# A change to a kernel

A Trainium2 kernel in Tile for eight cores. Each change is traced through the code before it is run; then its result is given, and at the end why.

## The inputs

From the reference program:

~~~python
D_MODEL = 1024
BATCH = 1
SEQ = 256
DEPTH = 2
PLE_DIM = 256
HEAD_DIM = 64
DIFF_HEADS = 4
DIFF_QK = 2 * HEAD_DIM
DIFF_V = 2 * HEAD_DIM
FOX_HEADS = 4
FOX_DIM = HEAD_DIM
RET_HEADS = 4
RET_DIM = HEAD_DIM
WA = DIFF_HEADS * DIFF_V
WB = FOX_HEADS * FOX_DIM
WC = RET_HEADS * RET_DIM
MIX_WIDTH = WA + WB + WC
IN_SIZES = (DIFF_HEADS * DIFF_QK, DIFF_HEADS * DIFF_QK, WA, WB, WB, WB, FOX_HEADS, WC, WC, WC, WC)
IN_COLS = sum(IN_SIZES)
Q_BLOCK = 128
RET_CHUNK = 128
RET_THETA = 10000.0
D_FF_DENSE = 2816
N_EXPERTS = 8
TOP_K = 2
D_FF_EXPERT = 3584
N_DENSE = (DEPTH + 1) // 2
N_MOE = DEPTH // 2
EPS = 1e-6
NEG_INF = -1e30
kernel_name = "hymba_diff_fox_retnet_moe_trunk"
_drawn_inputs = setup_float32
def setup_float32(seed: int = 0) -> dict:
    key = jax.random.key(0)
    ks = jax.random.split(key, 26)
    f32 = jnp.float32
    def nrm(k, shape, scale):
        return jax.random.normal(k, shape, f32) * scale
    def gain(k, shape):
        return 1.0 + 0.05 * jax.random.normal(k, shape, f32)
    return {
        "x": nrm(ks[0], (BATCH, SEQ, D_MODEL), 1.0),
        "p": nrm(ks[1], (DEPTH, BATCH, SEQ, PLE_DIM), 1.0),
        "norm_mix": gain(ks[2], (DEPTH, D_MODEL)),
        "w_in": nrm(ks[3], (DEPTH, D_MODEL, IN_COLS), D_MODEL ** -0.5),
        "b_forget": 3.0 + 0.5 * jax.random.normal(ks[4], (DEPTH, FOX_HEADS), f32),
        "lambda_q1": nrm(ks[5], (DEPTH, HEAD_DIM), 0.1),
        "lambda_k1": nrm(ks[6], (DEPTH, HEAD_DIM), 0.1),
        "lambda_q2": nrm(ks[7], (DEPTH, HEAD_DIM), 0.1),
        "lambda_k2": nrm(ks[8], (DEPTH, HEAD_DIM), 0.1),
        "diff_subln": gain(ks[9], (DEPTH, DIFF_V)),
        "ret_gn": gain(ks[10], (DEPTH, WC)),
        "w_out": nrm(ks[11], (DEPTH, MIX_WIDTH, D_MODEL), MIX_WIDTH ** -0.5),
        "norm_ffn": gain(ks[12], (DEPTH, D_MODEL)),
        "dense_w_gate": nrm(ks[13], (N_DENSE, D_MODEL, D_FF_DENSE), D_MODEL ** -0.5),
        "dense_w_up": nrm(ks[14], (N_DENSE, D_MODEL, D_FF_DENSE), D_MODEL ** -0.5),
        "dense_w_down": nrm(ks[15], (N_DENSE, D_FF_DENSE, D_MODEL), D_FF_DENSE ** -0.5),
        "router": nrm(ks[16], (N_MOE, D_MODEL, N_EXPERTS), D_MODEL ** -0.5),
        "moe_w_gate": nrm(ks[17], (N_MOE, N_EXPERTS, D_MODEL, D_FF_EXPERT), D_MODEL ** -0.5),
        "moe_w_up": nrm(ks[18], (N_MOE, N_EXPERTS, D_MODEL, D_FF_EXPERT), D_MODEL ** -0.5),
        "moe_w_down": nrm(ks[19], (N_MOE, N_EXPERTS, D_FF_EXPERT, D_MODEL), D_FF_EXPERT ** -0.5),
        "ple_norm": gain(ks[20], (DEPTH, D_MODEL)),
        "ple_gate": nrm(ks[21], (DEPTH, D_MODEL, D_MODEL), D_MODEL ** -0.5),
        "ple_proj": nrm(ks[22], (DEPTH, PLE_DIM, D_MODEL), PLE_DIM ** -0.5),
        "final_norm": gain(ks[23], (D_MODEL,)),
    }
def setup_float32(seed=0):
    import zlib
    import numpy as np
    out = dict(_drawn_inputs(seed))
    spreads = {}
    factors = {'ple_norm': 4.411}
    for name, (base, spread) in spreads.items():
        noise = np.random.default_rng([zlib.crc32(name.encode()), seed]).standard_normal(out[name].shape)
        drawn = base * np.exp(spread * noise) if base else spread * noise
        out[name] = __import__('jax').numpy.asarray(drawn.astype(out[name].dtype))
    for name, factor in factors.items():
        out[name] = (out[name] * factor).astype(out[name].dtype)
    return out
def setup_inputs():
    return {k: jnp.asarray(v).astype(jnp.bfloat16) for k, v in setup_float32(0).items()}
~~~

## The kernel

This version passes the check below. Parts that the changes do not touch are left out, as marked.

~~~python
import math
import numpy as np
import ml_dtypes
from concourse import mybir
import concourse.bass as bass
C8 = ("core_a", "core_b", "hbm")
G8 = [list(range(8))]
AF = mybir.ActivationFunctionType
OP = mybir.AluOpType
AX = mybir.AxisListType
bf = mybir.dt.bfloat16
f32 = mybir.dt.float32
EPS = 1e-6
def input_shard_spec():
    return {
        "dense_w_gate": (None, None, C8),
        "dense_w_up": (None, None, C8),
        "dense_w_down": (None, C8, None),
        "moe_w_gate": (None, C8, None, None),
        "moe_w_up": (None, C8, None, None),
        "moe_w_down": (None, C8, None, None),
    }
CI, CTRI, CONE, CR, CIOTA = 0, 128, 256, 384, 512
NA = 768
CD, CCK, CSK, CCQ, CSQ = 0, 256, 512, 768, 896
CM, CS1 = 1024, 1280
NB = 1536
def _tables():
    i = np.arange(128)
    A = np.zeros((128, NA), np.float32)
    A[:, CI:CI + 128] = np.eye(128)
    A[:, CTRI:CTRI + 128] = (i[:, None] <= i[None, :])
    A[:, CONE:CONE + 128] = 1.0
    for j in range(32):
        A[64 + j + 32, CR + 64 + j] = -1.0
        A[64 + j, CR + 64 + j + 32] = 1.0
    A[:, CIOTA:CIOTA + 256] = np.arange(1, 257)[None, :]
    B = np.zeros((8, 128, NB), np.float32)
    half = 32
    inv = 10000.0 ** (-np.arange(half, dtype=np.float64) / half)
    ang = np.arange(256)[None, :] * inv[:, None]
    cos, sin = np.cos(ang), np.sin(ang)
    ck = np.ones((128, 256)); ck[64:96] = cos; ck[96:128] = cos
    sk = np.zeros((128, 256)); sk[64:96] = sin; sk[96:128] = sin
    cq = ck.copy(); cq[:64] = 0.125
    k = np.arange(256)
    for c in range(8):
        h, s = c // 2, c % 2
        q = s * 128 + i
        for t32 in range(32):
            B[c, t32, CS1 + (t32 // 16) * 128 + c * 16 + t32 % 16] = 1.0
        B[c, :, CM:CM + 256] = np.where(k[None, :] <= q[:, None], 0.0, -1e30)
        lg = math.log1p(-2.0 ** (-5.0 - h))
        for kt in range(2):
            kk = kt * 128 + i
            d = q[None, :] - kk[:, None]
            B[c, :, CD + kt * 128:CD + kt * 128 + 128] = np.where(d >= 0, np.exp(np.maximum(d, 0) * lg), 0.0) * 0.125
        B[c, :, CCK:CCK + 256] = ck
        B[c, :, CSK:CSK + 256] = sk
        B[c, :, CCQ:CCQ + 128] = cq[:, s * 128:s * 128 + 128]
        B[c, :, CSQ:CSQ + 128] = sk[:, s * 128:s * 128 + 128]
    return A.astype(ml_dtypes.bfloat16), B.astype(ml_dtypes.bfloat16)
QD, KD, VV, FF, QF, KF, GG, NW = 0, 128, 256, 512, 516, 644, 772, 836
def kernel(tc, ins, outs):
    nc = tc.nc
    out = outs[0]
    V, S, P, T, Y = nc.vector, nc.scalar, nc.gpsimd, nc.tensor, nc.sync
    tabA, tabB = _tables()
    dA = nc.inline_tensor(tabA, name="tabA")
    dB = nc.inline_tensor(tabB, name="tabB")
    S.preload_act_table_set("natural_log_exp_and_others")
    pid = Y.partition_id()
    hid = nc.s_assert_within(Y.snap(pid >> 1), 0, 3, skip_runtime_bounds_check_because="pid is below 8")
    sid = pid
    ppid = T.partition_id()
    psid = nc.s_assert_within(T.snap(ppid & 1), 0, 1, skip_runtime_bounds_check_because="one bit")
    with tc.sbuf_pool(name="wt", bufs=1) as wp, tc.sbuf_pool(name="cn", bufs=1) as cp, \
            tc.sbuf_pool(name="ac", bufs=1) as ap, tc.psum_pool(name="ps", bufs=8) as pp, \
            tc.manual_schedule(engines={mybir.EngineType.PE, mybir.EngineType.Activation}):
        def ps(shape=(128, 512), dt=f32, name="ps"):
            return pp.tile(list(shape), dt, tag="ps", name=name)
        wz = cp.tile([128, 512], bf, name="wz")
        V.memset(wz[:], 0.0)
        def warm(n):
            sc = ps(name="sc")
            for _ in range(n):
                T.matmul(sc[:], wz[:, 0:128], wz[:], start=True, stop=True)
        warm(9)
        gate = [None]
        def load(dst, src):
            d = Y.dma_start(out=dst, in_=src)
            if gate[0] is not None:
                tc.add_manual_dep(d.ins, gate[0].ins.name, mybir.DependencyInfo(
                    mybir.DependencyClass.Sync, mybir.DependencyReason.DATA), reason="load window")
            return d
        x = ap.tile([128, 2, 1024], bf, name="x", tag="big")
        for t in range(2):
            load(x[:, t], ins["x"][0, t * 128:(t + 1) * 128, :])
        cA = cp.tile([128, NA], bf, name="cA")
        load(cA[:, 0:128], dA[:, 0:128])
        ident, tri, ones = cA[:, CI:CI + 128], cA[:, CTRI:CTRI + 128], cA[:, CONE:CONE + 128]
        trione = cA[:, CTRI:CTRI + 256]
        grow = cp.tile([64, 128], bf, name="grow")
        V.memset(grow[:], 1.0)
        load(grow[0:16, :], ins["norm_mix"][:, :].rearrange("l (m p) -> (l m) p", p=128))
        def load_win(l, part=3):
            if part & 1:
                win[l] = wp.tile([128, 8, NW], bf, name=f"win{l}", tag="win")
            w = win[l]
            src = ins["w_in"][l].rearrange("(k p) f -> p k f", p=128)
            sf = src[:, :, 1536:3080].rearrange("p k (j c) -> p k j c", c=772)
            def fr(o, b):
                for j in range(2):
                    load(w[:, :, o + 64 * j:o + 64 * j + 64], sf[:, :, j, bass.ds(hid * 64 + b, 64)])
            if part & 1:
                fr(KF, 256)
                fr(QF, 0)
                load(w[:, :, FF:FF + 1], src[:, :, bass.ds(hid + 2304, 1)])
                for o, b in ((KD, 512), (QD, 0)):
                    load(w[:, :, o:o + 128], src[:, :, bass.ds(hid * 128 + b, 128)])
            if part & 2:
                load(w[:, :, GG:GG + 64], src[:, :, bass.ds(hid * 64 + 3076, 64)])
                load(w[:, :, VV:VV + 128], src[:, :, bass.ds(hid * 128 + 1024, 128)])
                fr(VV + 128, 512)
        def load_wo(l):
            w = wp.tile([128, 2, 1024], bf, name=f"wo{l}", tag="wo")
            load(w[:, 0, :], ins["w_out"][l, bass.ds(hid * 128, 128), :])
            load(w[0:64, 1, :], ins["w_out"][l, bass.ds(hid * 64 + 512, 64), :])
            load(w[64:128, 1, :], ins["w_out"][l, bass.ds(hid * 64 + 768, 64), :])
            return w
        def load_ple(l, part=3):
            g = []
            for q in range(2):
                if part >> q & 1:
                    t = wp.tile([128, 4, 1024], bf, name=f"pg{l}{q}", tag="mw", bufs=NMW)
                    load(t[:], ins["ple_gate"][l, 512 * q:512 * q + 512, :].rearrange("(k p) f -> p k f", p=128))
                    g.append(t)
            return g
        def load_pp(l):
            pr = wp.tile([128, 2, 1024], bf, name=f"pj{l}", tag="pj")
            load(pr[:], ins["ple_proj"][l].rearrange("(k p) f -> p k f", p=128))
            po = ap.tile([32, 256], bf, name=f"po{l}", tag="po")
            for s in range(2):
                load(po[s * 16:s * 16 + 16, :], ins["p"][l, 0, bass.ds(pid * 16 + s * 128, 16), :])
            return pr, po
        win = [None, None]
        load_win(0)
        load(cA[:, 128:NA], dA[:, 128:NA])
        cB = cp.tile([128, NB], bf, name="cB")
        load(cB[:], dB[bass.ds(pid, 1), :, :].rearrange("o p f -> (o p) f"))
        bfg = cp.tile([128, 2], bf, name="bfg")
        load(bfg[:], ins["b_forget"][:, bass.ds(hid, 1)].rearrange("l o -> (l o)").partition_broadcast(128))
        NMW = 14
        dg = wp.tile([128, 8, 352], bf, name="dg", tag="mw", bufs=NMW)
        du = wp.tile([128, 8, 352], bf, name="du", tag="mw", bufs=NMW)
        dd = wp.tile([128, 3, 1024], bf, name="dd", tag="mw", bufs=NMW)
        load(dg[:], ins["dense_w_gate"][0].rearrange("(k p) f -> p k f", p=128))
        lamv = cp.tile([128, 4, 128], bf, name="lamv")
        for j, nm in enumerate(("lambda_q1", "lambda_k1", "lambda_q2", "lambda_k2")):
            load(lamv[:, j, :], ins[nm][:, :].rearrange("l d -> (l d)").partition_broadcast(128))
        load(du[:], ins["dense_w_up"][0].rearrange("(k p) f -> p k f", p=128))
        for r0, nm in ((16, "norm_ffn"), (32, "ple_norm")):
            load(grow[r0:r0 + 16, :], ins[nm][:, :].rearrange("l (m p) -> (l m) p", p=128))
        load(grow[48:56, :], ins["final_norm"][:].rearrange("(m p) -> m p", p=128))
        gvb = cp.tile([128, 2, 192], bf, name="gvb")
        for l in range(2):
            load(gvb[:, l, 0:128], ins["diff_subln"][l, :].partition_broadcast(128))
            load(gvb[:, l, 128:192], ins["ret_gn"][l, bass.ds(hid * 64, 64)].partition_broadcast(128))
        load(dd[:, 0:2, :], ins["dense_w_down"][0, 0:256, :].rearrange("(k p) f -> p k f", p=128))
        load(dd[0:96, 2, :], ins["dense_w_down"][0, 256:352, :])
        xo = ap.tile([32, 1024], bf, name="xo", tag="xo")
        for s in range(2):
            load(xo[s * 16:s * 16 + 16, :], ins["x"][0, bass.ds(pid * 16 + s * 128, 16), :])
        wo = [load_wo(0), None]
        rt = cp.tile([128, 8, 8], bf, name="rt")
        load(rt[:], ins["router"][0].rearrange("(k p) e -> p k e", p=128))
        pj = [load_pp(0), None]
        pg = [None, None]
        moew = {}
        def load_moe(kind, j, hf):
            if hf == 0:
                moew[kind, j] = wp.tile([128, 8, 512] if kind != "d" else [128, 4, 1024], bf, name=f"mw{kind}{j}", tag="mw", bufs=NMW)
            t = moew[kind, j]
            if kind == "d":
                src = ins["moe_w_down"][0, 0, j * 512:(j + 1) * 512, :].rearrange("(k p) f -> p k f", p=128)
                load(t[:, 2 * hf:2 * hf + 2], src[:, 2 * hf:2 * hf + 2])
            else:
                nm = "moe_w_gate" if kind == "g" else "moe_w_up"
                src = ins[nm][0, 0, :, j * 512:(j + 1) * 512].rearrange("(k p) f -> p k f", p=128)
                load(t[:, 4 * hf:4 * hf + 4], src[:, 4 * hf:4 * hf + 4])
        moeq = [(k, j, hf) for j in range(7) for k in ("g", "u", "d") for hf in range(2)]
        def prefetch(n):
            for _ in range(n):
                if moeq:
                    load_moe(*moeq.pop(0))
        prefetch(4)
        epsc = cp.tile([128, 1], f32, name="epsc")
        V.memset(epsc[:], EPS)
        gT = cp.tile([128, 56], f32, name="gT")
        def gains(lo, hi):
            gps = ps((128, 64), bf, "gps")
            T.transpose(gps[:, 0:hi], grow[0:hi, :], cA[0:hi, CI:CI + hi])
            V.tensor_copy(gT[:, lo:hi], gps[:, lo:hi])
        ss = ap.tile([128, 2], f32, name="ss", tag="ss")
        sr = ap.tile([128, 2, 2], f32, name="sr", tag="sr")
        srb = ap.tile([128, 2], bf, name="srb", tag="srb")
        dgr = ap.tile([128, 2, 2, 128], bf, name="dgr", tag="dgr")
        junk = ap.tile([128, 1024], bf, name="junk", tag="snd0")
        gains(0, 16)
        for t in range(2):
            u = slice(t, t + 1)
            if t == 0:
                S.activation(junk[:], x[:, t], AF.Square, scale=1.0 / 32, accum_out=ss[:, u])
            else:
                bs = ap.tile([128, 2, 6], f32, name="bs0", tag="bs0")
                mv = ap.tile([128, 2], f32, name="mv0", tag="mv0")
                for q in range(2):
                    V.bn_stats(bs[:, q], x[:, t, q * 512:q * 512 + 512])
                V.bn_aggr(mv[:], bs[:])
                V.scalar_tensor_tensor(ss[:, u], mv[:, 0:1], mv[:, 0:1], mv[:, 1:2], OP.mult, OP.add)
            S.activation(ss[:, u], ss[:, u], AF.Ln, bias=epsc[:])
            S.activation(ss[:, u], ss[:, u], AF.Exp, scale=-0.5)
            V.tensor_copy(srb[:, u], ss[:, u])
            V.tensor_copy(sr[:, 0, u], srb[:, u])
            V.tensor_tensor(sr[:, 1, u], ss[:, u], sr[:, 0, u], OP.subtract)
            for a in range(2):
                V.tensor_scalar(dgr[:, t, a], ident, sr[:, a, u], None, OP.mult)
        xnT0 = ap.tile([128, 2, 8, 2, 128], bf, name="xnT0", tag="xnT0")
        for mp in range(4):
# ... lines 230 to 238 left out
            for q in range(2):
                m = 2 * mp + q
                V.scalar_tensor_tensor(xnT0[:, 1, m], pt[:, q], gT[:, m:m + 1], xnT0[:, 0, m], OP.mult, OP.subtract)
        lam = []
        gvec = cp.tile([128, 2, 192], f32, name="gvec")
        def lambdas():
            for l in range(2):
                lam_init = 0.8 - 0.6 * math.exp(-0.3 * l)
                pr = ap.tile([128, 2, 64], f32, name="lpr", tag="lpr")
                sm = cp.tile([128, 2], f32, name=f"lsm{l}")
                for j in range(2):
                    P.tensor_tensor(pr[:, j], lamv[:, 2 * j, l * 64:l * 64 + 64], lamv[:, 2 * j + 1, l * 64:l * 64 + 64], OP.mult)
                V.tensor_reduce(sm[:], pr[:], AX.X, OP.add)
                S.activation(sm[:], sm[:], AF.Exp)
                nl = cp.tile([128, 1], f32, name=f"nlam{l}")
                V.tensor_tensor(nl[:], sm[:, 1:2], sm[:, 0:1], OP.subtract)
                V.tensor_scalar(nl[:], nl[:], -lam_init, None, OP.add)
                lam.append(nl)
                P.tensor_scalar(gvec[:, l, 0:128], gvb[:, l, 0:128], 1.0 - lam_init, None, OP.mult)
                P.tensor_copy(gvec[:, l, 128:192], gvb[:, l, 128:192])
        hT = cp.tile([128, 8, 32], f32, name="hT")
        def own_x():
            gains(16, 56)
            xops = ps((128, 8, 32), bf, "xops")
            for m in range(8):
                T.transpose(xops[:, m, :], xo[:, m * 128:(m + 1) * 128], cA[0:32, CI:CI + 32])
            V.tensor_copy(hT[:], xops[:])
        ppo = [None, None]
        def ple_pre(l):
            pr, po = pj[l]
            pt = ps((128, 2, 32), bf, "ppt")
            for k in range(2):
                T.transpose(pt[:, k, :], po[:, k * 128:(k + 1) * 128], cA[0:32, CI:CI + 32])
            pT = ap.tile([128, 2, 32], bf, name="pT", tag="pT")
            V.tensor_copy(pT[:], pt[:])
            pq = ps((128, 8, 32), f32, "pq")
            for m in range(8):
                for k in range(2):
                    T.matmul(pq[:, m, :], pr[:, k, m * 128:(m + 1) * 128], pT[:, k, :], start=(k == 0), stop=(k == 1))
            o = ap.tile([128, 8, 32], f32, name="ppo", tag="ppo")
            S.activation(o[:], pq[:], AF.Copy, scale=0.5)
            ppo[l] = o
        HV = (slice(0, 4), slice(4, 8))
        def gcol(gc, hf):
            return gT[:, gc + 4 * hf:gc + 4 * hf + 4].unsqueeze(2).to_broadcast([128, 4, 32])
        def bc4(r):
            return r[:].unsqueeze(1).to_broadcast([128, 4, 32])
        def halves(t):
            return [t[:, u] for u in HV]
        def norm_own(hp, gc, dst, nwarm=0):
            sq = ap.tile([128, 8, 32], bf, name="sq", tag="sq")
            hg = ap.tile([128, 8, 32], f32, name="hg", tag="hg")
            st = ps((128, 32), f32, "st")
            for hf in range(2):
                S.activation(sq[:, HV[hf]], hp[hf], AF.Square)
# ... lines 294 to 296 left out
            r = ap.tile([128, 32], f32, name="rstd", tag="rstd")
# ... lines 298 to 304 left out
        def open_window(trigger):
            with tc.high_priority():
                n = P.nop()
            tc.add_manual_dep(n.ins, trigger.ins.name, mybir.DependencyInfo(
                mybir.DependencyClass.NoSync, mybir.DependencyReason.DATA), reason="behind the send")
            gate[0] = n
        def exchange(srcs, dsts, **pat):
            with tc.collective(replica_groups=G8, shared_outs=list(dsts), sems=len(srcs)) as cc:
                inc = [cc.remote_dma_broadcast_einops(d, a, remote_sem=cc.sems[i], **pat) for i, (a, d) in enumerate(zip(srcs, dsts))]
                open_window(cc.last_trigger)
                for i, d in enumerate(dsts):
                    cc.wait_inc(cc.sems[i], inc[i], acquire=[d])
        def allgather(srcs, dsts):
            exchange(srcs, dsts, repeat="R p f -> S p R f")
        def alltoall(srcs, dsts):
            exchange(srcs, dsts, rearrange="R p S f -> S p R f")
        def residual(dst):
            h2 = ap.tile([128, 2, 256], bf, name="h2", tag="h2")
            hf_ = hT[:].rearrange("p m t -> p (m t)")
            V.tensor_copy(h2[:, 0], hf_)
            V.tensor_tensor(h2[:, 1], hf_, h2[:, 0], OP.subtract)
            for hf in range(2):
                for a in range(2):
                    T.matmul(dst[hf], ident, h2[:, a, hf * 128:hf * 128 + 128], start=(a == 0), stop=False)
        def mixer(l, rhs_all, rhs_own, lhs_tok):
            w = win[l]
            def acc(dst, terms):
                for i, (a, b) in enumerate(terms):
                    T.matmul(dst, a, b, start=(i == 0), stop=(i == len(terms) - 1))
# ... lines 334 to 336 left out
            fr = ap.tile([128, 384], bf, name="fr", tag="fr")
# ... lines 338 to 341 left out
            z = ap.tile([128, 2], f32, name="z", tag="z")
            az = ap.tile([128, 2], f32, name="az", tag="az")
# ... lines 344 to 349 left out
            zh = ap.tile([128, 2], bf, name="zh", tag="zh")
            zf = ap.tile([128, 2, 2], f32, name="zf", tag="zf")
# ... lines 352 to 354 left out
            nlb = ap.tile([128, 2, 2, 128], bf, name="nlb", tag="nlb")
# ... lines 356 to 361 left out
            dT = ap.tile([128, 384], bf, name="dT", tag="dT")
# ... lines 363 to 366 left out
            r1 = ap.tile([128, 384], f32, name="r1", tag="r1")
            r2 = ap.tile([128, 384], f32, name="r2", tag="r2")
            frr = ap.tile([128, 384], bf, name="frr", tag="frr")
# ... lines 370 to 382 left out
            vt = ap.tile([128, 2, 256], bf, name="vt", tag="vt")
            vps = []
            def vproj(t):
                vp = ps(name="vp")
                acc(vp[:, 0:256], [(lt, w[:, k, VV:VV + 256]) for k in range(8) for lt in lhs_tok(t, k)])
                vps.append(vp)
            vproj(0)
            sF = ps((128, 256), f32, "sF")
            sR = ps((128, 256), f32, "sR")
            T.matmul(sF[:], frr[0:64, 256:384], frr[0:64, 0:256], start=True, stop=False, **kw)
            for a in range(2):
                T.matmul(sF[:], nlb[:, a, 0], trione, start=False, stop=False, **kw)
                T.matmul(sF[:, 128:256], nlb[:, a, 1], tri, start=False, stop=False, **kw)
            T.matmul(sF[:], ident, cB[:, CM:CM + 256], start=False, stop=True, **kw)
            for t in range(2):
                T.matmul(sR[:, t * 128:t * 128 + 128], frr[64:128, t * 128:t * 128 + 128], frr[64:128, 256:384], start=True, stop=True, **kw)
            vproj(1)
            if l == 0:
                lambdas()
            ge = ap.tile([128, 64], f32, name="ge", tag="ge")
            V.tensor_scalar(ge[:], gps_[:, 0:64], -80.0, None, OP.max)
            S.activation(ge[:], ge[:], AF.Exp, scale=-1.0)
            V.tensor_scalar(ge[:], ge[:], 1.0, None, OP.add)
            V.reciprocal(ge[:], ge[:])
            V.tensor_tensor(ge[:], ge[:], gps_[:, 0:64], OP.mult)
            nm = ap.tile([128, 3], f32, name="nm", tag="nm")
            sm = ap.tile([128, 3], f32, name="sm", tag="sm")
            pd = ap.tile([128, 2, 256], f32, name="pd", tag="pd")
            pr = ap.tile([128, 2, 256], bf, name="pr", tag="pr")
            for j, sc in ((0, sA), (1, sB)):
                V.tensor_reduce(nm[:, j:j + 1], sc[:], AX.X, OP.max, negate=True)
                S.activation(pd[:, j], sc[:], AF.Exp, bias=nm[:, j:j + 1], accum_out=sm[:, j:j + 1])
            V.reciprocal(sm[:, 0:2], sm[:, 0:2])
            c1 = ap.tile([128, 1], f32, name="c1", tag="c1")
            V.tensor_tensor(c1[:], sm[:, 1:2], lam[l][:], OP.mult)
            V.tensor_scalar(pd[:, 0], pd[:, 0], sm[:, 0:1], None, OP.mult)
            V.scalar_tensor_tensor(pr[:, 0], pd[:, 1], c1[:], pd[:, 0], OP.mult, OP.add)
            V.tensor_reduce(nm[:, 2:3], sF[:], AX.X, OP.max, negate=True)
            S.activation(pr[:, 1], sF[:], AF.Exp, bias=nm[:, 2:3], accum_out=sm[:, 2:3])
            aT = ap.tile([128, 256], bf, name="aT", tag="aT")
            V.tensor_tensor(aT[:], sR[:], cB[:, CD:CD + 256], OP.mult)
            V.reciprocal(sm[:, 2:3], sm[:, 2:3])
            pT = ap.tile([128, 4, 128], bf, name="PT", tag="PT")
            S.activation(vt[:, 0], vps[0][:, 0:256], AF.Copy)
            S.activation(vt[:, 1], vps[1][:, 0:256], AF.Copy)
            for j in range(2):
                ptp = ps((128, 2, 128), bf, "ptp")
                for t in range(2):
                    T.transpose(ptp[:, t], pr[:, j, t * 128:t * 128 + 128], ident)
                V.tensor_copy(pT[:, 2 * j:2 * j + 2], ptp[:])
            oA = ps((128, 128), f32, "oA")
# ... lines 434 to 441 left out
            t0 = ap.tile([128, 128], f32, name="t0", tag="t0")
            ob = ap.tile([128, 256], bf, name="ob", tag="ob")
            st = ap.tile([128, 3], f32, name="stt", tag="stt")
            bs = ap.tile([128, 6], f32, name="bs", tag="bs")
            S.activation(t0[:], oA[:], AF.Square, scale=128.0 ** -0.5, accum_out=st[:, 2:3])
            V.bn_stats(bs[:], oB[:, 64:128])
            V.bn_aggr(st[:, 0:2], bs[:])
            S.activation(st[:, 1:3], st[:, 1:3], AF.Ln, bias=epsc[:])
            S.activation(st[:, 1:3], st[:, 1:3], AF.Exp, scale=-0.5)
            V.scalar_tensor_tensor(ge[:], oB[:, 64:128], st[:, 0:1], ge[:], OP.subtract, OP.mult)
# ... lines 452 to 455 left out
            oT = ap.tile([128, 2, 128], bf, name="oT", tag="oT")
# ... lines 457 to 459 left out
            snd = [ap.tile([128, 8, 4, 16], bf, name=f"snd{hf}", tag=f"snd{hf}") for hf in range(2)]
# ... lines 461 to 471 left out
            rcv = [ap.tile([128, 8, 64], bf, name=f"rcv{hf}", tag=f"rcv{hf}") for hf in range(2)]
            alltoall([t[:].rearrange("p S m i -> p S (m i)") for t in snd], [t[:] for t in rcv])
            if l == 0:
                own_x()
# ... lines 476 to 478 left out
            for hf in range(2):
                rv = rcv[hf][:].rearrange("p (h s) f -> p h s f", s=2)
                for h in range(4):
                    T.matmul(red[hf][:].rearrange("p m s i -> p s m i"), ident, rv[:, h].rearrange("p s (m i) -> p s m i", i=16), start=False, stop=(h == 3))
            return [t[:].rearrange("p m s i -> p m (s i)") for t in red]
        def ag_xn(hp, gc, nxt=None, nwarm=0):
            xn = [ap.tile([128, 4, 32], bf, name=f"xn{q}", tag=f"xn{q}") for q in range(2)]
            norm_own(hp, gc, xn, nwarm)
            if nxt is not None:
                S.preload_act_table_set(nxt)
            ev = [ap.tile([128, 8, 4, 2, 16], bf, name=f"ev{q}", tag=f"ag{q}") for q in range(2)]
            allgather([t[:].rearrange("p m t -> p (m t)") for t in xn], [t[:].rearrange("p R m s i -> p R (m s i)") for t in ev])
            return ev
        def reduce_ffn(snd, nwarm=5):
            rcv = [ap.tile([128, 8, 128], bf, name=f"rcvf{q}", tag=f"rcv{q}") for q in range(2)]
            alltoall([t[:].rearrange("p S m s i -> p S (m s i)") for t in snd], [t[:] for t in rcv])
            red = [ps((128, 128), f32, "red") for _ in range(2)]
            residual([t[:] for t in red])
            warm(nwarm)
            for hf in range(2):
                for r in range(8):
                    T.matmul(red[hf][:], ident, rcv[hf][:, r], start=False, stop=(r == 7))
            return [t[:].rearrange("p (m t) -> p m t", t=32) for t in red]
        def ple(hp, l):
            hg = ap.tile([128, 8, 32], bf, name="hgp", tag="hgp")
            sq = ap.tile([128, 8, 32], bf, name="sqp", tag="sq")
            for hf in range(2):
                V.tensor_tensor(hg[:, HV[hf]], hp[hf], gcol(32 + 8 * l, hf), OP.mult)
                S.activation(sq[:, HV[hf]], hp[hf], AF.Square)
            for hf in range(2):
                V.tensor_copy(hT[:, HV[hf]], hp[hf])
            st = ps((128, 32), f32, "stp")
            r = ap.tile([128, 32], f32, name="rstdp", tag="rstd")
            th = ap.tile([128, 8, 32], f32, name="th", tag="th")
            zps = []
            for hf in range(2):
                zp = ps((128, 4, 32), f32, "zp")
                zps.append(zp)
                for q in range(4):
                    m = 4 * hf + q
                    for k in range(8):
                        T.matmul(zp[:, q, :], pg[l][k // 4][:, k % 4, m * 128:m * 128 + 128], hg[:, k, :], start=(k == 0), stop=(k == 7))
                    if m == 1:
                        for k in range(8):
                            T.matmul(st[:], ones, sq[:, k, :], start=(k == 0), stop=(k == 7))
            S.activation(r[:], st[:], AF.Ln, bias=epsc[:], scale=1.0 / 1024)
            S.activation(r[:], r[:], AF.Exp, scale=-0.5)
            S.preload_act_table_set("silu_and_others")
            for hf in range(2):
                u = HV[hf]
                V.tensor_tensor(th[:, u], zps[hf][:], bc4(r), OP.mult)
                S.activation(th[:, u], th[:, u], AF.Tanh, scale=0.5)
                V.scalar_tensor_tensor(th[:, u], th[:, u], 1.0, ppo[l][:, u], OP.add, OP.mult)
                V.tensor_tensor(hT[:, u], hT[:, u], th[:, u], OP.add)
            S.preload_act_table_set("natural_log_exp_and_others")
        def regroup(ev, engs):
            et = ap.tile([128, 2, 8, 128], bf, name="evt", tag="agt")
            for s in range(2):
                for hf in range(2):
                    dst = et[:, s, 4 * hf:4 * hf + 4].rearrange("p m (R i) -> p m R i", i=16)
                    src = ev[hf][:, :, :, s, :].rearrange("p R m i -> p m R i")
                    if engs[2 * s + hf] is S:
                        S.activation(dst, src, AF.Copy)
                    else:
                        engs[2 * s + hf].tensor_copy(dst, src)
            return et
        def allk(ev):
            return lambda k: ev[k // 4][:, :, k % 4, :, :].rearrange("p R s i -> p s R i")
        hp = mixer(0, lambda k: [xnT0[:, a, k].rearrange("p s t -> p (s t)") for a in range(2)],
              lambda k: [xnT0[:, a, k, bass.ds(psid, 1), :].rearrange("p o t -> p (o t)") for a in range(2)],
              lambda t, k: [xnT0[:, a, k, t, :] for a in range(2)])
        pg[0] = load_ple(0, 1)
        prefetch(1)
        ev = ag_xn(hp, 16, "silu_and_others", 5)
        for hf in range(2):
            V.tensor_copy(hT[:, HV[hf]], hp[hf])
        pg[0] += load_ple(0, 2)
        ple_pre(0)
# ... lines 557 to 559 left out
        hF = ap.tile([128, 3, 256], bf, name="hF", tag="hF")
        rows = (128, 128, 96)
        for j in range(3):
# ... lines 563 to 567 left out
            sl = ap.tile([128, 256], bf, name="sl", tag="sl", bufs=2)
            S.activation(sl[:n], gu[:n, 0], AF.Silu)
            V.tensor_tensor(hF[:n, j], gu[:n, 1], sl[:n], OP.mult)
        def new_snd():
            return [ap.tile([128, 8, 4, 2, 16], bf, name=f"sndf{q}", tag=f"snd{q}") for q in range(2)]
        snd = new_snd()
        def snd_evac(pt, m0, eng):
            for s in range(2):
                dst = snd[m0 // 4][:, :, m0 % 4:m0 % 4 + 2, s, :].rearrange("p S m i -> p m S i")
                src = pt[:, :, s * 128:s * 128 + 128].rearrange("p m (S i) -> p m S i", i=16)
                if eng == 0:
                    V.tensor_copy(dst, src)
                else:
                    S.activation(dst, src, AF.Copy)
# ... lines 582 to 589 left out
        hp = reduce_ffn(snd)
# ... lines 591 to 598 left out
        hp = mixer(1, lambda k: [allk(ev)(k)],
              lambda k: [et[:, bass.ds(psid, 1), k, :].rearrange("p o t -> p (o t)")],
              lambda t, k: [et[:, t, k, :]])
        prefetch(1)
        xnh = [ap.tile([128, 4, 32], bf, name=f"xnh{q}", tag=f"xn{q}") for q in range(2)]
        hg, rs = norm_own(hp, 24, xnh)
        S.preload_act_table_set("silu_and_others")
        ev = [ap.tile([128, 8, 4, 2, 16], bf, name=f"evr{q}", tag=f"ag{q}") for q in range(2)]
        wrcv = ap.tile([128, 8, 2], f32, name="wrcv", tag="wrcv")
# ... lines 608 to 613 left out
        xnl = ap.tile([128, 8, 32], bf, name="xnl", tag="xnl")
        V.tensor_tensor(hg[:], hg[:], rs[:].unsqueeze(1).to_broadcast([128, 8, 32]), OP.mult)
        for hf in range(2):
# ... lines 617 to 622 left out
        t8 = ap.tile([32, 8], f32, name="t8", tag="t8")
        mid = ap.tile([32, 1], f32, name="mid", tag="mid")
        th8 = ap.tile([32, 8], f32, name="th8", tag="th8")
        wr = ap.tile([32, 8], bf, name="wr", tag="wr")
        wm = ap.tile([32, 8], f32, name="wm", tag="wm")
# ... lines 628 to 635 left out
        wsnd = ap.tile([128, 8, 2], f32, name="wsnd", tag="wsnd")
        V.tensor_copy(wsnd[:], spp[:])
        for hf in range(2):
# ... lines 639 to 648 left out
        xtok = ap.tile([128, 2, 1024], bf, name="xtok", tag="big")
# ... lines 650 to 661 left out
        gw = ap.tile([128, 2], f32, name="gw", tag="gw")
        gwb = ap.tile([128, 2], bf, name="gwb", tag="gwb")
        sel = ap.tile([128, 2], f32, name="sel", tag="sel")
        selb = ap.tile([128, 2], bf, name="selb", tag="selb")
# ... lines 666 to 676 left out
        cnt_i = ap.tile([1, 1], mybir.dt.int32, name="cnt_i", tag="cnt_i")
        V.tensor_scalar(cnt_i[:], pos[0:1, 2:3], 1.0, None, OP.max)
        posS = ap.tile([128, 2], f32, name="posS", tag="posS")
        V.tensor_copy(posS[:], pos[:, 0:2])
        Sd = ap.tile([128, 2, 256], bf, name="Sd", tag="Sd")
        for s in range(2):
            V.tensor_scalar(Sd[:, s], cA[:, CIOTA:CIOTA + 256], posS[:, s:s + 1], sel[:, s:s + 1], OP.is_equal, OP.mult)
        ET = mybir.EngineType
# ... lines 685 to 693 left out
        def dyn_copy(q, dst, src):
            if q % 2 == 0:
                c = V.tensor_copy(dst.shape_from_register(vr2), src.shape_from_register(vr2))
                tc.add_manual_dep(c.ins, vmove.ins.name, mybir.DependencyInfo(
                    mybir.DependencyClass.NoSync, mybir.DependencyReason.DATA), reason="shape register")
            else:
                S.activation(dst.shape_from_register(ar2), src.shape_from_register(ar2), AF.Copy)
        xe = ap.tile([128, 8, 256], bf, name="xe", tag="agt")
# ... lines 702 to 709 left out
        SdT0 = ap.tile([128, 256], bf, name="SdT0", tag="SdT0")
        SdT1 = ap.tile([128, 128], bf, name="SdT1", tag="SdT1")
        wslS = ap.tile([128, 2], f32, name="wslS", tag="wslS")
        def combine_tables():
            sdt = ps((128, 3, 128), bf, "sdt")
            T.transpose(sdt[:, 0], Sd[:, 0, 0:128], ident)
            T.transpose(sdt[:, 1], Sd[:, 1, 0:128], ident)
            T.transpose(sdt[:, 2], Sd[:, 1, 128:256], ident)
            wsl = ps((128, 2), f32, "wsl")
            for b in range(2):
                for s in range(2):
                    T.matmul(wsl[:, b:b + 1], Sd[:, s, b * 128:b * 128 + 128], gwb[:, s:s + 1], start=(s == 0), stop=(s == 1), **gk)
            V.tensor_copy(wslS[:], wsl[:])
            V.tensor_scalar(SdT0[:], sdt[:, 0:2].rearrange("p s t -> p (s t)"), wslS[:, 0:1], None, OP.mult)
            V.tensor_scalar(SdT1[:], sdt[:, 2], wslS[:, 1:2], None, OP.mult)
        H = wp.tile([128, 28, 256], bf, name="H", tag="win")
        yTs = ap.tile([128, 8, 256], bf, name="yTs", tag="big")
        sls = [ap.tile([128, 256], bf, name=f"sle{q}", tag=f"sle{q}") for q in range(4)]
        for q in range(4):
            P.memset(sls[q][:], 0.0)
        yT = []
        def down(f, ms=range(8)):
            wd = moew["d", f // 4]
            for m in ms:
                T.matmul(yT[m // 2][:, m % 2].shape_from_register(tr), wd[:, f % 4, m * 128:m * 128 + 128],
                         H[:, f].shape_from_register(tr), start=False, stop=(f == 27), **gk)
        LAG = 3
        for f in range(28):
# ... lines 738 to 747 left out
            if f == 2:
                for q in range(4):
                    y = ps((128, 2, 256), f32, f"yT{q}")
                    T.matmul(y[:].rearrange("p a t -> p (a t)"), wz[:, 0:128], wz[:], start=True, stop=False, **gk)
                    yT.append(y)
                P.memset(yTs[:], 0.0)
            if f >= LAG:
                down(f - LAG)
        S.preload_act_table_set("natural_log_exp_and_others")
        for f in range(28 - LAG, 24):
            down(f)
        snd = new_snd()
        yb = ap.tile([128, 2, 1024], bf, name="yb", tag="xnT0")
        def y_tr(q):
            tp = ps((128, 2, 2, 128), bf, "tp")
            for b in range(2):
                for i in range(2):
                    T.transpose(tp[:, b, i], yTs[:, 2 * q + i, b * 128:b * 128 + 128], ident)
            dst, src = yb[:, :, q * 256:q * 256 + 256], tp[:].rearrange("p b m f -> p b (m f)")
            if q % 2 == 0:
                S.activation(dst, src, AF.Copy)
            else:
                V.tensor_copy(dst, src)
        def y_out(q):
            dp = ps((128, 2, 256), f32, "dpm")
            for i in range(2):
                u = slice((2 * q + i) * 128, (2 * q + i) * 128 + 128)
                T.matmul(dp[:, i], yb[:, 0, u], SdT0[:], start=True, stop=False, **gk)
                T.matmul(dp[:, i, 128:256], yb[:, 1, u], SdT1[:], start=False, stop=True, **gk)
            snd_evac(dp, 2 * q, q % 2)
        last = list(range(max(24, 28 - LAG), 28))
        for q in range(6):
            if q < 4:
                for f in last:
                    down(f, (2 * q, 2 * q + 1))
                dyn_copy(q, yTs[:, 2 * q:2 * q + 2, :], yT[q][:])
            if 0 <= q - 1 < 4:
                y_tr(q - 1)
            if 0 <= q - 2 < 4:
                y_out(q - 2)
        hp = reduce_ffn(snd, 8)
        ple(hp, 1)
        sq = ap.tile([128, 8, 32], bf, name="sqf", tag="sq")
        hg = ap.tile([128, 8, 32], bf, name="hgf", tag="hgp")
        for hf in range(2):
            V.tensor_tensor(hg[:, HV[hf]], hT[:, HV[hf]], gcol(48, hf), OP.mult)
            S.activation(sq[:, HV[hf]], hT[:, HV[hf]], AF.Square)
        ytp = [ps((32, 4, 128), f32, "yt0"), ps((32, 4, 128), f32, "yt1")]
        yt = [ap.tile([32, 4, 128], bf, name=f"yt{q}", tag=f"yt{q}") for q in range(2)]
        st = ps((32, 1), f32, "stf")
        for m in range(8):
            T.matmul(st[:], sq[:, m, :], ones[:, 0:1], start=(m == 0), stop=(m == 7))
        r = ap.tile([32, 1], f32, name="rstdf", tag="rstdf")
        S.activation(r[:], st[:], AF.Ln, bias=epsc[0:32], scale=1.0 / 1024)
        S.activation(r[:], r[:], AF.Exp, scale=-0.5)
        for m in range(8):
            T.matmul(ytp[m // 4][:, m % 4], hg[:, m, :], ident, start=True, stop=True)
        V.tensor_scalar(yt[0][:], ytp[0][:], r[:], None, OP.mult)
        S.activation(yt[1][:], ytp[1][:], AF.Copy, scale=r[:])
        fin = wp.tile([32, 2, 8, 512], bf, name="fin", tag="win")
# ... lines 808 to 815 left out
~~~

## The check

Each version is built for the chip and then run in the instruction-level simulator with its race detector on. The run must end, and the outputs must be finite and agree with the reference within bounds. A version can fail by a data race, a semaphore race, a deadlock, NaN or inf, wrong values, a read of memory that it has not written, or a refusal by the build. The simulator fills memory that was never written with NaN and refuses most reads of bytes that still belong to an earlier tile. Tile gives a tile its slot at its first write; tiles of one tag take their slots in the order in which the code first writes them, while other ready work may be reordered; a deadlock over slots is found when the kernel is built. The race detector takes semaphore waits and drains, with what follows from them, as order. Queue order serves between TensorE's matmuls and transposes, except in the row-tile case below; on another engine it does not order a compute instruction's write after an earlier compute instruction's read, whatever the distance. It also counts as data races, when nothing orders them, two engines on one PSUM bank and 32-partition quadrant, reads included; two matmuls from different row tiles of one tiling mode into one bank and quadrant; and two Pool instructions in which different Q7 cores both read or both write the same 16 partitions, the cores being counted from each operand's start partition. A wait on an engine's compute instruction covers its earlier compute instructions. Most reads of SBUF or PSUM bytes last written under another tensor's name are refused, padding included.

## Change 1, to the kernel above

~~~diff
--- before.py
+++ after.py
@@ -20,8 +20,8 @@
         "moe_w_up": (None, C8, None, None),
         "moe_w_down": (None, C8, None, None),
     }
-CI, CTRI, CONE, CR, CIOTA = 0, 128, 256, 384, 512
-NA = 768
+CI, CR, CTRI, CONE, CIOTA = 0, 128, 256, 384, 512
+NA, NL = 768, 258
 CD, CCK, CSK, CCQ, CSQ = 0, 256, 512, 768, 896
 CM, CS1 = 1024, 1280
 NB = 1536
@@ -29,12 +29,9 @@
     i = np.arange(128)
     A = np.zeros((128, NA), np.float32)
     A[:, CI:CI + 128] = np.eye(128)
-    A[:, CTRI:CTRI + 128] = (i[:, None] <= i[None, :])
-    A[:, CONE:CONE + 128] = 1.0
     for j in range(32):
         A[64 + j + 32, CR + 64 + j] = -1.0
         A[64 + j, CR + 64 + j + 32] = 1.0
-    A[:, CIOTA:CIOTA + 256] = np.arange(1, 257)[None, :]
     B = np.zeros((8, 128, NB), np.float32)
     half = 32
     inv = 10000.0 ** (-np.arange(half, dtype=np.float64) / half)
@@ -59,7 +56,8 @@
         B[c, :, CSK:CSK + 256] = sk
         B[c, :, CCQ:CCQ + 128] = cq[:, s * 128:s * 128 + 128]
         B[c, :, CSQ:CSQ + 128] = sk[:, s * 128:s * 128 + 128]
-    return A.astype(ml_dtypes.bfloat16), B.astype(ml_dtypes.bfloat16)
+    A[0:4, 256:258] = [[-1, 0], [0, -1], [1, 0], [0, 1]]
+    return A[:, :NL].astype(ml_dtypes.bfloat16), B.astype(ml_dtypes.bfloat16)
 QD, KD, VV, FF, QF, KF, GG, NW = 0, 128, 256, 512, 516, 644, 772, 836
 def kernel(tc, ins, outs):
     nc = tc.nc
@@ -145,7 +143,9 @@
             return pr, po
         win = [None, None]
         load_win(0)
-        load(cA[:, 128:NA], dA[:, 128:NA])
+        load(cA[:, 128:256], dA[:, 128:256])
+        smask = cp.tile([4, 2], bf, name="smask")
+        load(smask[:], dA[0:4, 256:258])
         cB = cp.tile([128, NB], bf, name="cB")
         load(cB[:], dB[bass.ds(pid, 1), :, :].rearrange("o p f -> (o p) f"))
         bfg = cp.tile([128, 2], bf, name="bfg")
@@ -155,17 +155,17 @@
         du = wp.tile([128, 8, 352], bf, name="du", tag="mw", bufs=NMW)
         dd = wp.tile([128, 3, 1024], bf, name="dd", tag="mw", bufs=NMW)
         load(dg[:], ins["dense_w_gate"][0].rearrange("(k p) f -> p k f", p=128))
-        lamv = cp.tile([128, 4, 128], bf, name="lamv")
+        lqk = cp.tile([4, 2, 64], bf, name="lqk")
         for j, nm in enumerate(("lambda_q1", "lambda_k1", "lambda_q2", "lambda_k2")):
-            load(lamv[:, j, :], ins[nm][:, :].rearrange("l d -> (l d)").partition_broadcast(128))
+            load(lqk[2 * (j // 2):2 * (j // 2) + 2, j % 2, :], ins[nm][:, :])
         load(du[:], ins["dense_w_up"][0].rearrange("(k p) f -> p k f", p=128))
         for r0, nm in ((16, "norm_ffn"), (32, "ple_norm")):
             load(grow[r0:r0 + 16, :], ins[nm][:, :].rearrange("l (m p) -> (l m) p", p=128))
         load(grow[48:56, :], ins["final_norm"][:].rearrange("(m p) -> m p", p=128))
-        gvb = cp.tile([128, 2, 192], bf, name="gvb")
+        gvb = cp.tile([1, 2, 192], bf, name="gvb")
         for l in range(2):
-            load(gvb[:, l, 0:128], ins["diff_subln"][l, :].partition_broadcast(128))
-            load(gvb[:, l, 128:192], ins["ret_gn"][l, bass.ds(hid * 64, 64)].partition_broadcast(128))
+            load(gvb[:, l, 0:128], ins["diff_subln"][l:l + 1, :])
+            load(gvb[:, l, 128:192], ins["ret_gn"][l:l + 1, bass.ds(hid * 64, 64)])
         load(dd[:, 0:2, :], ins["dense_w_down"][0, 0:256, :].rearrange("(k p) f -> p k f", p=128))
         load(dd[0:96, 2, :], ins["dense_w_down"][0, 256:352, :])
         xo = ap.tile([32, 1024], bf, name="xo", tag="xo")
@@ -194,6 +194,12 @@
                 if moeq:
                     load_moe(*moeq.pop(0))
         prefetch(4)
+        P.memset(cA[:, CONE:CONE + 128], 1.0)
+        P.memset(cA[:, CTRI:CTRI + 128], 1.0)
+        P.affine_select(out=cA[:, CTRI:CTRI + 128], in_=cA[:, CTRI:CTRI + 128], pattern=[[1, 128]], base=0, channel_multiplier=-1, compare_op=OP.is_ge, fill=0.0)
+        ioi = ap.tile([128, 256], mybir.dt.int32, name="ioi", tag="ioi")
+        P.iota(ioi[:], pattern=[[1, 256]], base=1, channel_multiplier=0)
+        P.tensor_copy(cA[:, CIOTA:CIOTA + 256], ioi[:])
         epsc = cp.tile([128, 1], f32, name="epsc")
         V.memset(epsc[:], EPS)
         gT = cp.tile([128, 56], f32, name="gT")
@@ -241,21 +247,27 @@
                 V.scalar_tensor_tensor(xnT0[:, 1, m], pt[:, q], gT[:, m:m + 1], xnT0[:, 0, m], OP.mult, OP.subtract)
         lam = []
         gvec = cp.tile([128, 2, 192], f32, name="gvec")
+        nlam = cp.tile([128, 2], f32, name="nlam")
         def lambdas():
+            pr = ap.tile([4, 64], f32, name="lpr", tag="lpr")
+            e4 = ap.tile([4, 1], f32, name="le4", tag="le4")
+            d4 = ap.tile([4, 2], f32, name="ld4", tag="ld4")
+            o4 = ap.tile([4, 128], f32, name="lo4", tag="lo4")
+            P.memset(o4[:], 1.0)
+            P.tensor_tensor(pr[:], lqk[:, 0], lqk[:, 1], OP.mult)
+            V.tensor_reduce(e4[:], pr[:], AX.X, OP.add)
+            S.activation(e4[:], e4[:], AF.Exp)
+            V.tensor_scalar(d4[:], smask[:], e4[:], None, OP.mult)
+            lps = ps((128, 2), f32, "lps")
+            T.matmul(lps[:], o4[:], d4[:], start=True, stop=True)
+            gp = ps((128, 384), f32, "gp")
+            T.matmul(gp[:], cA[0:1, CONE:CONE + 128], gvb[:].rearrange("o l f -> o (l f)"), start=True, stop=True)
+            V.tensor_copy(gvec[:], gp[:].rearrange("p (l f) -> p l f", l=2))
             for l in range(2):
                 lam_init = 0.8 - 0.6 * math.exp(-0.3 * l)
-                pr = ap.tile([128, 2, 64], f32, name="lpr", tag="lpr")
-                sm = cp.tile([128, 2], f32, name=f"lsm{l}")
-                for j in range(2):
-                    P.tensor_tensor(pr[:, j], lamv[:, 2 * j, l * 64:l * 64 + 64], lamv[:, 2 * j + 1, l * 64:l * 64 + 64], OP.mult)
-                V.tensor_reduce(sm[:], pr[:], AX.X, OP.add)
-                S.activation(sm[:], sm[:], AF.Exp)
-                nl = cp.tile([128, 1], f32, name=f"nlam{l}")
-                V.tensor_tensor(nl[:], sm[:, 1:2], sm[:, 0:1], OP.subtract)
-                V.tensor_scalar(nl[:], nl[:], -lam_init, None, OP.add)
-                lam.append(nl)
-                P.tensor_scalar(gvec[:, l, 0:128], gvb[:, l, 0:128], 1.0 - lam_init, None, OP.mult)
-                P.tensor_copy(gvec[:, l, 128:192], gvb[:, l, 128:192])
+                V.tensor_scalar(nlam[:, l:l + 1], lps[:, l:l + 1], -lam_init, None, OP.add)
+                lam.append(nlam[:, l:l + 1])
+                P.tensor_scalar(gvec[:, l, 0:128], gvec[:, l, 0:128], 1.0 - lam_init, None, OP.mult)
         hT = cp.tile([128, 8, 32], f32, name="hT")
         def own_x():
             gains(16, 56)
@@ -414,7 +426,7 @@
                 S.activation(pd[:, j], sc[:], AF.Exp, bias=nm[:, j:j + 1], accum_out=sm[:, j:j + 1])
             V.reciprocal(sm[:, 0:2], sm[:, 0:2])
             c1 = ap.tile([128, 1], f32, name="c1", tag="c1")
-            V.tensor_tensor(c1[:], sm[:, 1:2], lam[l][:], OP.mult)
+            V.tensor_tensor(c1[:], sm[:, 1:2], lam[l], OP.mult)
             V.tensor_scalar(pd[:, 0], pd[:, 0], sm[:, 0:1], None, OP.mult)
             V.scalar_tensor_tensor(pr[:, 0], pd[:, 1], c1[:], pd[:, 0], OP.mult, OP.add)
             V.tensor_reduce(nm[:, 2:3], sF[:], AX.X, OP.max, negate=True)
@@ -502,12 +514,15 @@
         def ple(hp, l):
             hg = ap.tile([128, 8, 32], bf, name="hgp", tag="hgp")
             sq = ap.tile([128, 8, 32], bf, name="sqp", tag="sq")
-            for hf in range(2):
-                V.tensor_tensor(hg[:, HV[hf]], hp[hf], gcol(32 + 8 * l, hf), OP.mult)
-                S.activation(sq[:, HV[hf]], hp[hf], AF.Square)
+            V.tensor_tensor(hg[:, HV[0]], hp[0], gcol(32 + 8 * l, 0), OP.mult)
+            S.activation(sq[:, HV[0]], hp[0], AF.Square)
+            S.activation(sq[:, HV[1]], hp[1], AF.Square)
+            V.tensor_tensor(hg[:, HV[1]], hp[1], gcol(32 + 8 * l, 1), OP.mult)
             for hf in range(2):
                 V.tensor_copy(hT[:, HV[hf]], hp[hf])
             st = ps((128, 32), f32, "stp")
+            for k in range(8):
+                T.matmul(st[:], ones, sq[:, k, :], start=(k == 0), stop=(k == 7))
             r = ap.tile([128, 32], f32, name="rstdp", tag="rstd")
             th = ap.tile([128, 8, 32], f32, name="th", tag="th")
             zps = []
@@ -518,9 +533,6 @@
                     m = 4 * hf + q
                     for k in range(8):
                         T.matmul(zp[:, q, :], pg[l][k // 4][:, k % 4, m * 128:m * 128 + 128], hg[:, k, :], start=(k == 0), stop=(k == 7))
-                    if m == 1:
-                        for k in range(8):
-                            T.matmul(st[:], ones, sq[:, k, :], start=(k == 0), stop=(k == 7))
             S.activation(r[:], st[:], AF.Ln, bias=epsc[:], scale=1.0 / 1024)
             S.activation(r[:], r[:], AF.Exp, scale=-0.5)
             S.preload_act_table_set("silu_and_others")
@@ -753,7 +765,6 @@
                 P.memset(yTs[:], 0.0)
             if f >= LAG:
                 down(f - LAG)
-        S.preload_act_table_set("natural_log_exp_and_others")
         for f in range(28 - LAG, 24):
             down(f)
         snd = new_snd()
@@ -776,22 +787,23 @@
                 T.matmul(dp[:, i, 128:256], yb[:, 1, u], SdT1[:], start=False, stop=True, **gk)
             snd_evac(dp, 2 * q, q % 2)
         last = list(range(max(24, 28 - LAG), 28))
-        for q in range(6):
+        for q in range(4):
+            for f in last:
+                down(f, (2 * q, 2 * q + 1))
+            dyn_copy(q, yTs[:, 2 * q:2 * q + 2, :], yT[q][:])
+        for q in range(5):
             if q < 4:
-                for f in last:
-                    down(f, (2 * q, 2 * q + 1))
-                dyn_copy(q, yTs[:, 2 * q:2 * q + 2, :], yT[q][:])
-            if 0 <= q - 1 < 4:
-                y_tr(q - 1)
-            if 0 <= q - 2 < 4:
-                y_out(q - 2)
-        hp = reduce_ffn(snd, 8)
+                y_tr(q)
+            if q > 0:
+                y_out(q - 1)
+        S.preload_act_table_set("natural_log_exp_and_others")
+        hp = reduce_ffn(snd, 4)
         ple(hp, 1)
         sq = ap.tile([128, 8, 32], bf, name="sqf", tag="sq")
         hg = ap.tile([128, 8, 32], bf, name="hgf", tag="hgp")
         for hf in range(2):
             V.tensor_tensor(hg[:, HV[hf]], hT[:, HV[hf]], gcol(48, hf), OP.mult)
-            S.activation(sq[:, HV[hf]], hT[:, HV[hf]], AF.Square)
+            P.tensor_tensor(sq[:, HV[hf]], hT[:, HV[hf]], hT[:, HV[hf]], OP.mult)
         ytp = [ps((32, 4, 128), f32, "yt0"), ps((32, 4, 128), f32, "yt1")]
         yt = [ap.tile([32, 4, 128], bf, name=f"yt{q}", tag=f"yt{q}") for q in range(2)]
         st = ps((32, 1), f32, "stf")
~~~

### Trace

1. Hunks in order.
- Constants: CR moves to 128, CTRI to 256, CONE to 384, CIOTA stays at 512. NL = 258.
- `_tables`: tri, ones and iota leave the table. A 4x2 mask is put at `A[0:4, 256:258]`. The inline tensor becomes 128 x 258.
- Loads: `cA[:, 128:256]`, and a new `smask` [4,2].
- `lamv` [128,4,128] becomes `lqk` [4,2,64]; `gvb` becomes [1,2,192].
- After `prefetch(4)`: Pool builds ones, tri and iota in `cA`, with a new tile `ioi` (int32).
- `lambdas`: a smaller `lpr`, new tiles `le4`, `ld4`, `lo4` and, allocated just before it, `nlam`, and two new PSUM tiles `lps` and `gp` of tag "ps".
- `c1` reads `lam[l]` without `[:]`.
- `ple`: Square order and the place of the `st` matmuls.
- End of the expert part: the table preload moves, the `down`/`y_tr`/`y_out` loop is split, `warm` count goes from 8 to 4.
- Final norm: squares move from ScalarE to Pool.

2. Table columns. CR occupies 128..255; the largest column written by `A[64 + j, CR + 64 + j + 32] = 1.0` is 128+64+31+32 = 255. Does the mask at 256 overlap it? No, it starts one column later, and the cut `A[:, :NL]` keeps 0..257. The three reads `dA[:, 0:128]`, `dA[:, 128:256]` and `dA[0:4, 256:258]` are all inside.
In `cA`, tri is 256..383 and ones 384..511, so `trione = cA[:, CTRI:CTRI + 256]` is still tri then ones. Iota is 512..767 and NA is still 768, so every column of the tile has a writer.

3. Pool-built constants. `affine_select` keeps `in_` where 0 + 1·f − p >= 0, otherwise fills 0. That is p <= f, the old `(i[:, None] <= i[None, :])`. The memset before it puts 1.0 in all of `in_`, so nothing unwritten is read.
`iota` with base 1 and pattern [[1, 256]] gives 1..256; bf16 holds every integer up to 256 exactly, so the copy is exact and the later `is_equal` test still meets its values.
Is one of these regions read before it is written? The printed readers are `norm_own`/`ple` (ones; `norm_own` is partly left out), `mixer` (tri, trione), `lambdas`, `Sd` and the `st` matmuls of the final norm (ones); all come later in the code. `gains(0, 16)` reads only the CI columns, which the first DMA fills.
Do two Pool instructions touch partitions through different cores? All operands start at partition 0, so core k always handles 16k..16k+15. The Trainium skill's GPSIMD reference warns that Pool instructions do not order cores against each other; here each core reads only what it wrote itself, and Tile places the waits.

4. Values of lambda. For j = 0, 1 the destination is `lqk[0:2, 0 or 1, :]`, for j = 2, 3 it is `lqk[2:4, ...]`, each [2,64] from a [2,64] input. Row 0: q1·k1 of layer 0; row 1: of layer 1; row 2: q2·k2 of layer 0; row 3: of layer 1. `e4` is exp of the row sums.
Mask columns are (−1,0,1,0) and (0,−1,0,1). The ones matmul over four rows gives, for l = 0, −e[0] + e[2]; for l = 1, −e[1] + e[3]. The old code computed `sm[:, 1:2]` minus `sm[:, 0:1]`, the same sign and the same pairs, then added −lam_init. The operands `o4` and `d4` are both fp32, K = 4, N = 2, into a PSUM tile: legal, and every partition gets the sum.

5. Values of gvec. `gp` is a K = 1 matmul of bf16 ones and the 384 bf16 gains, each multiplied by 1 and accumulated in fp32: exact. 384 fp32 is 1536 bytes, within one bank. `gvb` has both column ranges loaded for both layers, 128 + 64 = 192, so no unwritten byte enters. VectorE copies PSUM to `gvec`, and Pool then works in place on SBUF, never on PSUM. Columns 128:192 need no scaling, as before.

6. PSUM slots in `lambdas`. At that point `sA`, `sB`, `gps_`, two `vp`, `sF` and `sR` are live: seven of eight slots from the printed names (their allocation is partly left out). `lps` takes the eighth, and `gp` would be a ninth. Does `gp` wait forever?
PE is in code order, so `gp` blocks later PE work. A slot comes free when the two `V.tensor_scalar(nlam[:, l:l + 1], lps[:, l:l + 1], ...)` have run. They stand after `V.tensor_copy(gvec[:], gp[:]...)` in the code, but only PE and Activation are fixed by `manual_schedule`; VectorE work that is ready may go first, and these two need only the `lps` matmul.
If a hidden tile made the live count eight, `lps` itself would wait. Then `V.tensor_scalar(ge[:], gps_[:, 0:64], ...)`, a reader of `gps_`, as well as the `sA` and `sB` reductions and exponentials, need neither `lps` nor `gp`. Activation order is `e4` Exp, `ge` Exp, then the `pd` Exps, none of which waits on these two matmuls. `c1` is the first to need `lam`, and it comes after the reads of `sA`. So a release is always reachable.

7. Row tiles and banks. `lps` and `gp` have separate tiles; both operands start at partition 0. If `gp` takes the bank of `lps`, the readers of `lps` have been waited for. No two row tiles meet in one bank.

8. `ple`. The `st` group now precedes `zp` on PE. It reads all of `sq`, written by two ScalarE Squares that depend only on `hp`. Can `st` and `zp` interleave in one bank? They are separate tiles, each its own bank. The two engines on `hp[1]` are now ScalarE first, then VectorE; Tile's bank tracking serialises a pair of engines on one bank. Live tiles: two `red`, `st`, two `zp`: five of eight.

9. Table preload. It now follows the last `y_out`. Between the old and the new place ScalarE runs only `AF.Copy`, in `dyn_copy`, `y_tr` and `snd_evac`; the ScalarE page states that copy appears in every set. `ple` needs Ln and Exp after the new place, and Activation is in code order, so the set is active. Silu before it keeps its own set.

10. Split loop. LAG = 3, so `range(25, 24)` is empty and `last` is 25, 26, 27. First loop q = 0: rows m 0, 1 for f 25..27 with `stop` at 27, then `dyn_copy` to `yTs[:, 0:2]`; q = 3 ends with m 6, 7. Second loop: q = 0 does `y_tr(0)`; q = 1 does `y_tr(1)`, `y_out(0)`; q = 4 does `y_out(3)`. Every index 0..3 is done once.
Slots: four `yT` plus `tp0`, `tp1`, `dp0` make seven with none of these released; the loop goes on to `tp3` and `dp3`, twelve in all, so it relies on releases, such as those of `yT` after the `dyn_copy` reads. ScalarE order is dyn 1, dyn 3, `y_tr(0)`, `y_tr(2)`, evac 1, evac 3; the PE work that each waits on is issued earlier. Could ScalarE dyn 3 hold back `y_tr(0)`'s copy in a cycle? Dyn 3 needs the `down` matmuls, all earlier on PE, and the earlier zero fill of `yTs`. The `yTs` zero fill at f == 2 remains, so the dynamic copies leave no unwritten tail.

11. Final squares. `P.tensor_tensor(sq, hT, hT, mult)` is SBUF to SBUF, fp32 in, bf16 out, the same value as Square; Pool never sees PSUM. `st` follows it under a Tile wait.

12. Space. `ioi` adds 1024 bytes and `lo4` 512; `lamv` gives back 768 net and `lpr` 256. The net growth is about half a KiB, and the total cannot be formed with the hidden tiles.

13. Weighing. No value, read or order failed. The riskiest new access is the `gp` matmul's first write with the eight slots full; it is closed by the `nlam` reads of `lps`, on an engine free to run them first. The remaining doubt is the builder's treatment of new Pool instructions and of that slot wait. The forecast is a pass.

Verdict before the run: it passes the check (chance of passing: 83 in 100).

### Result

The version was refused by the build.

~~~text
ValueError: Not enough space for pool "ac" with 62.3125 kb per partition, max_allocated=0 in MemoryType.SB. There was 62.125 kb per partition left
Pool allocated at kernel.py:90
~~~

## Trying a fix

The build says that pool "ac" needs 62.3125 kb per partition and only 62.125 kb is left, so it is 0.1875 kb, or 192 bytes, too large. With 32-byte padding, `ioi` adds 1024 bytes to "ac", `lo4` 512, `le4` and `ld4` 32 each, and `lpr` gives back 256: 1344 more. Pool "cn" shrinks by 832: `lamv` to `lqk` frees 768, the old `lsm` and `nlam` tiles 128, while `smask` and `nlam` take 64. The growth is 512 bytes where 320 were free. The largest addition, the `ioi` line, holds space for the whole kernel under its own tag, though one copy ends its use. A repair must supply 192 bytes. `Sd` is also 1024 bytes, and its first write reads the iota columns that this copy fills, so sharing its slot adds no new order.

~~~diff
--- before.py
+++ after.py
@@ -198,5 +198,5 @@
         P.memset(cA[:, CTRI:CTRI + 128], 1.0)
         P.affine_select(out=cA[:, CTRI:CTRI + 128], in_=cA[:, CTRI:CTRI + 128], pattern=[[1, 128]], base=0, channel_multiplier=-1, compare_op=OP.is_ge, fill=0.0)
-        ioi = ap.tile([128, 256], mybir.dt.int32, name="ioi", tag="ioi")
+        ioi = ap.tile([128, 256], mybir.dt.int32, name="ioi", tag="Sd")
         P.iota(ioi[:], pattern=[[1, 256]], base=1, channel_multiplier=0)
         P.tensor_copy(cA[:, CIOTA:CIOTA + 256], ioi[:])
~~~

Pool "ac" drops by 1024 bytes to 61.3125 kb against 62.125 kb left. `ioi` is written first in code order, and `Sd` must wait for its copy, which it already does through `cA`; both halves of `Sd` are written before any read. No cycle over the slot appears. The remaining risk is a second fault that the refusal hid, chiefly the PSUM slots of `lps` and `gp` beside left-out tiles, or the new Pool instructions. A pass is likely. Chance of passing: 85 in 100.

The patched version passed the check.

The pass confirms that freeing the 1024 bytes of `ioi` is enough and that the other hunks hold together under the check; no hunk was tested alone, and the patched version was not run on a chip. The patch cures the fault. It gives up no part of the change and no overlap, since `Sd` already waits for the copy into `cA`. By size the slot of `PT`, also 1024 bytes, would serve too, but the first write of `PT` would then gain a wait for that copy, and no run here tried it.

## Why change 1 failed

The rule that decides the case is one of capacity. Tiles of one tag share that tag's slots, sized to the largest of them, while a tag of its own holds its space for the whole life of the pool, however short the tile's use. The build's allocator enforces this across all the pools. Before the change 320 bytes were spare, and the table's iota columns came by DMA and needed no staging tile.

On a chip. The build refuses this version, so no program exists and nothing reaches a chip.

The trace in hindsight. Step 12 went wrong. It found the growth, "about half a KiB", then closed on "the total cannot be formed with the hidden tiles", without trying.

The `tile` lines are printed. Their tags, at the largest tile each and rounded up to 32 bytes, give 63808 bytes for "ac", the message's own figure; "wt" comes to 139264 (`win` 16384, `wo` 4096, `mw` 14 x 8192, `pj` 4096) and the printed "cn" to 9952. Together that is 213024, already 32 above the 208 KiB (212992) that the Trainium skill's SBUF page gives as usable. The message's shortage is 160 larger, which the printed tiles do not explain; the sign is the same.

Step 12 also left out `le4`, `ld4` and `smask`, which add 96 in 32-byte units, and the removed `lsm` pair and the two `nlam` tiles that become one, which give back 64 and 32; these happen to cancel against one another, so its growth stands. Step 13 looked for the risk in PSUM slots and named the builder's treatment of Pool instructions, not space. The patched version passed with both of those as they were.

To carry over. When a change gives a new SBUF tile its own tag, or enlarges the largest tile of a tag, add up every tag of all the SBUF pools, each times its `bufs` and with small tiles rounded up, against the usable SBUF size, however small the net growth.
